# A change to a kernel

A Trainium2 kernel in Tile for eight cores. Each change is traced through the code before it is run; then its result is given, and at the end why.

## The inputs

From the reference program:

~~~python
D_MODEL = 1024
BATCH = 1
SEQ = 256
DEPTH = 1
CHUNK = 64
Q_BLOCK = 128
EPS = 1e-6
D_ATTN = D_MODEL // 2
HEAD_DIM = 64
N_HEADS = D_ATTN // HEAD_DIM
N_IDX_HEADS = 4
IDX_DIM = 64
TOPK_MAX = 256
D_POOL = D_MODEL // 2
POOL_WINDOWS = (2, 4, 8, 16)
N_POOL_GROUPS = len(POOL_WINDOWS)
POOL_GROUP_DIM = D_POOL // N_POOL_GROUPS
N_BRANCH = 2
N_EXPERTS = 32
TOP_K_EXPERTS = 4
D_EXPERT = D_MODEL
SWIGLU_LIMIT = 7.0
SWIGLU_ALPHA = 1.702
_WIDTHS = (D_ATTN, D_ATTN, D_ATTN, N_IDX_HEADS * IDX_DIM, IDX_DIM, N_IDX_HEADS, D_POOL, N_BRANCH * D_MODEL)
D_IN_PROJ = sum(_WIDTHS)
SPLIT_OFFSETS = tuple(int(v) for v in np.cumsum(_WIDTHS)[:-1])
kernel_name = "hybrid_dsa_pool_moe_block"
_drawn_inputs = setup_float32
def setup_float32(seed: int = 0) -> dict:
    key = jax.random.key(0)
    ks = jax.random.split(key, 20)
    f32 = jnp.float32
    nrm = lambda k, shape, s: jax.random.normal(k, shape, f32) * s
    return {
        "x": nrm(ks[0], (BATCH, SEQ, D_MODEL), 1.0),
        "attn_norm_g": 1.0 + nrm(ks[1], (DEPTH, D_MODEL), 0.05),
        "w_in": nrm(ks[2], (DEPTH, D_MODEL, D_IN_PROJ), D_MODEL ** -0.5),
        "q_norm_g": 1.0 + nrm(ks[3], (DEPTH, HEAD_DIM), 0.05),
        "k_norm_g": 1.0 + nrm(ks[4], (DEPTH, HEAD_DIM), 0.05),
        "pool_w": nrm(ks[5], (DEPTH, N_POOL_GROUPS, POOL_GROUP_DIM, POOL_GROUP_DIM), POOL_GROUP_DIM ** -0.5),
        "pool_b": nrm(ks[6], (DEPTH, D_POOL), 0.02),
        "pool_scale": 1.0 + nrm(ks[7], (DEPTH, D_POOL), 0.05),
        "w_branch_attn": nrm(ks[8], (DEPTH, D_ATTN, D_MODEL), D_ATTN ** -0.5),
        "w_branch_pool": nrm(ks[9], (DEPTH, D_POOL, D_MODEL), D_POOL ** -0.5),
        "w_out": nrm(ks[10], (DEPTH, D_MODEL, D_MODEL), D_MODEL ** -0.5),
        "ffn_norm_g": 1.0 + nrm(ks[11], (DEPTH, D_MODEL), 0.05),
        "router_w": nrm(ks[12], (DEPTH, D_MODEL, N_EXPERTS), D_MODEL ** -0.5),
        "router_b": nrm(ks[13], (DEPTH, N_EXPERTS), 0.01),
        "expert_w1": nrm(ks[14], (DEPTH, N_EXPERTS, D_MODEL, 2 * D_EXPERT), D_MODEL ** -0.5),
        "expert_b1": nrm(ks[15], (DEPTH, N_EXPERTS, 2 * D_EXPERT), 0.02),
        "expert_w2": nrm(ks[16], (DEPTH, N_EXPERTS, D_EXPERT, D_MODEL), D_EXPERT ** -0.5),
        "expert_b2": nrm(ks[17], (DEPTH, N_EXPERTS, D_MODEL), 0.02),
    }
def setup_float32(seed=0):
    import zlib
    import numpy as np
    out = dict(_drawn_inputs(seed))
    spreads = {}
    factors = {'q_norm_g': 4.13, 'k_norm_g': 3.072, 'expert_b1': 5.503, 'expert_b2': 6.362}
    for name, (base, spread) in spreads.items():
        noise = np.random.default_rng([zlib.crc32(name.encode()), seed]).standard_normal(out[name].shape)
        drawn = base * np.exp(spread * noise) if base else spread * noise
        out[name] = __import__('jax').numpy.asarray(drawn.astype(out[name].dtype))
    for name, factor in factors.items():
        out[name] = (out[name] * factor).astype(out[name].dtype)
    return out
def setup_inputs():
    return {k: jnp.asarray(v).astype(jnp.bfloat16) for k, v in setup_float32(0).items()}
~~~

## The kernel

This version passes the check below. Parts that the changes do not touch are left out, as marked.

~~~python
import ml_dtypes
import numpy as np
import concourse.bass as bass
from concourse import mybir
from concourse.kernels.custom_comms.mesh import (
    tile_mesh_allgather_device,
    tile_mesh_alltoall_device,
)
F32 = mybir.dt.float32
BF = mybir.dt.bfloat16
F16 = mybir.dt.float16
ACT = mybir.ActivationFunctionType
ALU = mybir.AluOpType
AX = mybir.AxisListType
GROUPS = [list(range(8))]
EIGHT = ("core_a", "core_b", "hbm")
S = 256
D = 1024
CAP = 64
NEG = -1.0e30
ZAP = -3.0e38
RING = 26
AHEAD = 4
def input_shard_spec():
    return {
        "pool_w": (None, ("core_a", "core_b"), None, "hbm"),
        "pool_b": (None, EIGHT),
# ... lines 28 to 36 left out
    }
def _tables():
    t = np.arange(S)
    pool = np.zeros((4, S, S), np.float32)
# ... lines 41 to 46 left out
    pool = np.concatenate([pool[:, 0:128, :], pool[:, 128:256, 128:256]], 2)
    hot = np.zeros((5, 2, 4, CAP), np.float32)
    for e in range(4):
        hot[e, 0, e] = 1.0
        hot[e, 1, e] = 2.0
    hot[4, 0] = 1.0
    one = np.concatenate([np.zeros((1, D)), np.ones((1, D))], 1)
    b16 = ml_dtypes.bfloat16
    return pool.astype(np.float16), hot.reshape(5, -1).astype(b16), one.astype(b16)
def kernel(tc, ins, outs):
    nc = tc.nc
# ... lines 58 to 66 left out
    with (
        tc.tile_pool(name="ring", bufs=RING) as ring,
        tc.tile_pool(name="big", bufs=8) as bigp,
        tc.tile_pool(name="sb", bufs=1) as sb,
        tc.tile_pool(name="tmp", bufs=1) as tmp,
        tc.tile_pool(name="ps", bufs=7, space=bass.MemoryType.PSUM) as psp,
        tc.tile_pool(name="psw", bufs=1, space=bass.MemoryType.PSUM) as pswp,
# ... lines 74 to 76 left out
    ):
        def bank(name):
            return psp.tile([128, 512], F32, name=name, tag="bank")
        def big(shape, dt, name):
            return bigp.tile(shape, dt, name=name, tag="big")
        onesb = sb.tile([128, 384], BF, name="onesb")
        nc.vector.memset(onesb[:], 1.0)
        warm = sb.tile([1, 2], F32, name="warm")
        nc.vector.memset(warm[:], 0.0)
        nc.scalar.activation(warm[:, 1:2], warm[:, 0:1], ACT.Exp)
        pwarm = pswp.tile([128, 512], F32, name="pwarm")
        def keep_warm(n, cols=256):
            for _ in range(n):
                nc.tensor.matmul(
                    pwarm[:, 0:cols], onesb[:, 0:128], onesb[:, 0:cols], start=True, stop=True, skip_group_check=True
                )
        keep_warm(26, 128)
        consts = sb.tile([128, 320], BF, name="consts")
        identb = consts[:, 0:128]
        tri = consts[:, 128:256]
        iota = consts[:, 256:320]
        nc.gpsimd.affine_select(
            out=identb, in_=onesb[:, 0:128], pattern=[[-1, 128]], compare_op=ALU.is_equal, fill=0.0, base=0,
            channel_multiplier=1,
        )
# ... lines 102 to 108 left out
        admb = tmp.tile([32, 512], F32, name="admb", tag="th")
# ... lines 110 to 112 left out
        g1 = sb.tile([128, 8], BF, name="g1")
# ... lines 114 to 117 left out
        widx = sb.tile([128, 8, 324], BF, name="widx")
        nc.sync.dma_start(out=widx[:], in_=win[:, :, 1536:1860])
        wqkvu = sb.tile([128, 8, 320], BF, name="wqkvu")
        uload = tmp.tile([128, 512], BF, name="uload", tag="pn")
        uslab = tmp.tile([128, 4, 2, 128], BF, name="uslab", tag="ln")
        nc.sync.dma_start(
            out=uload[:], in_=win[:, bass.ds(sp_pid, 1), 1860:2372].rearrange("p o c -> p (o c)")
        )
        nc.sync.dma_start(out=wqkvu[:, :, 0:64], in_=win[:, :, bass.ds(sp_pid * 64, 64)])
        nc.sync.dma_start(out=wqkvu[:, :, 64:128], in_=win[:, :, bass.ds(sp_pid * 64 + 512, 64)])
        nc.sync.dma_start(out=wqkvu[:, :, 128:192], in_=win[:, :, bass.ds(sp_pid * 64 + 1024, 64)])
        ptab = sb.tile([128, 384], F16, name="ptab")
        nc.sync.dma_start(
            out=ptab[:], in_=pool_tab[bass.ds(sp_pid // 2, 1), :, :].rearrange("o p t -> p (o t)")
        )
        small = sb.tile([64, 4], BF, name="small")
        poolw = sb.tile([128, 64], BF, name="poolw")
        nc.sync.dma_start(out=poolw[:], in_=ins["pool_w"][0, 0])
        wg = sb.tile([128, 8, 2, 128], BF, name="wg")
        nc.sync.dma_start(
            out=wg[:].rearrange("p k b c -> p k (b c)"),
            in_=win[:, :, bass.ds((sp_pid % 2) * 1024 + (sp_pid // 2) * 256 + 2372, 256)],
        )
        wb = sb.tile([128, 4, 256], BF, name="wb")
        with tc.If(sp_pid % 2 == 0) as even:
            nc.sync.dma_start(out=wb[:], in_=ins["w_branch_attn"][0].rearrange("(p k) c -> p k c", k=4))
        with even.Else():
            nc.sync.dma_start(out=wb[:], in_=ins["w_branch_pool"][0].rearrange("(p k) c -> p k c", k=4))
        wo = sb.tile([128, 8, 256], BF, name="wo")
        nc.sync.dma_start(out=wo[:], in_=ins["w_out"][0].rearrange("(k p) c -> p k c", p=128))
        xown = sb.tile([128, 256], BF, name="xown")
        rw = sb.tile([128, 2, 32], BF, name="rw")
        g2rows = sb.tile([8, 128], BF, name="g2rows")
        rows = sb.tile([1, 32], BF, name="rows")
        rbr = sb.tile([128, 32], BF, name="rbr")
        b1 = sb.tile([5, 2 * D], BF, name="b1")
        b2 = sb.tile([4, D], BF, name="b2")
        hot = sb.tile([5, 2, 4, CAP], BF, name="hot")
        w1 = ins["expert_w1"]
        w2 = ins["expert_w2"]
        stages = [("w1", 0), ("w1", 1), ("w1", 2), ("w1", 3), ("w2", 0), ("w2", 1)]
        stream = [(kind, i, k) for kind, i in stages for k in range(8)]
        chunks = {}
        issued = []
        def load_chunk(key):
            kind, e, k = key
            if kind == "w1":
                t = ring.tile([128, 2, D], BF, name="chunk", tag="chunk")
                for j in range(2):
                    track(nc.sync.dma_start(
                        out=t[:, j, :], in_=w1[0, e, k * 128:(k + 1) * 128, j * D:(j + 1) * D]
                    ))
            else:
                t = ring.tile([128, 2, 4, 256], BF, name="chunk", tag="chunk")
                q, h = k // 2, k % 2
                last = key == stream[-1]
                for lo_k, hi_k in ((0, 2), (2, 3), (3, 4)) if last else ((0, 4),):
                    for j in range(2):
                        load = nc.sync.dma_start(
                            out=t[:, j, lo_k:hi_k],
                            in_=w2[
                                0, 2 * e + j, h * 512 + lo_k * 128:h * 512 + hi_k * 128, q * 256:(q + 1) * 256
                            ].rearrange("(k p) c -> p k c", p=128),
                        )
                        if not last:
                            track(load)
            chunks[key] = t
        def track(i):
            if len(issued) >= AHEAD:
                tc.add_manual_dep(
                    i.ins,
                    issued[-AHEAD].ins.name,
                    mybir.DependencyInfo(mybir.DependencyClass.Sync, mybir.DependencyReason.DATA),
                    reason="keep few weight loads in flight",
                )
            issued.append(i)
        for key in stream[:RING]:
            load_chunk(key)
        identf = sb.tile([128, 128], F32, name="identf")
        ident16 = sb.tile([128, 128], F16, name="ident16")
        identn = sb.tile([32, 32], BF, name="identn")
        fold = sb.tile([128, 48], BF, name="fold")
        pick = sb.tile([128, 48], BF, name="pick")
        onesf = sb.tile([128, 128], F32, name="onesf")
        mhalf = sb.tile([128, 4], F32, name="mhalf")
        nc.gpsimd.memset(mhalf[:], -0.5)
        nc.gpsimd.memset(onesf[:], 1.0)
        g1f = sb.tile([128, 8], F32, name="g1f")
        nc.scalar.copy(g1f[:], g1[:])
        nc.vector.tensor_copy(identf[:], identb)
        hi = big([128, 8, S], BF, "hi")
        lo = big([128, 8, S], BF, "lo")
        ss = sb.tile([128, 2], F32, name="ss")
        junk = tmp.tile([128, D], BF, name="junk", tag="gm")
        pts = []
        for j in range(4):
            pts.append(psp.tile([128, 2, S], BF, name="xT", tag="bank"))
        for a in range(2):
            for k in range(8):
                nc.tensor.transpose(
                    pts[k // 2][:, k % 2, a * 128:(a + 1) * 128],
                    xs[:, a, :].rearrange("p (c k) -> p k c", k=8)[:, k, :],
                    identb,
                )
        for a in range(2):
# ... lines 223 to 225 left out
        msq = sb.tile([128, 2], F32, name="msq")
        rs = sb.tile([128, 2], F32, name="rs")
# ... lines 228 to 231 left out
        tile_mesh_alltoall_device(
            tc, wqkvu[:, :, 192:320], uslab[:].rearrange("p g t c -> p (g t) c"), "R p S f -> S p R f",
            replica_groups=GROUPS, stream="u",
        )
        nc.gpsimd.dma_start(out=small[:, 0:1], in_=ins["q_norm_g"][0].unsqueeze(1))
# ... lines 237 to 251 left out
        own = sb.tile([128, 2, 8, 32], BF, name="own")
        nc.scalar.copy(own[:, 0], hi[:, :, bass.ds(act_pid * 32, 32)])
        diag = tmp.tile([128, 2, 128], F32, name="diag", tag="dg")
        for k in range(8):
# ... lines 256 to 263 left out
        for k in range(8):
            for hl in (hi, lo):
                for c in range(2):
                    nc.tensor.matmul(
                        pik[c * 64:(c + 1) * 64, 0:S], widx[:, k, 256:320], hl[:, k, :], start=n == 0, stop=n == 15,
                        skip_group_check=True,
                    )
                n += 1
# ... lines 272 to 290 left out
        ik = sb.tile([128, S], F32, name="ik")
        nc.scalar.copy(ik[:], pik[:, 0:S])
        iq = sb.tile([128, 2, 32], F32, name="iq")
        nc.vector.tensor_copy(iq[:].rearrange("p a c -> p (a c)"), piq[:, 0:64])
        iw = sb.tile([32, 4], F32, name="iw")
# ... lines 296 to 298 left out
        rsb = sb.tile([128, S], F32, name="rsb_s")
        relu = big([32, 4, S], F32, "relu")
        pd = [bank("pd0"), bank("pd1")]
        for t in range(2):
            for r in range(2):
# ... lines 304 to 307 left out
                nc.scalar.activation(relu[:, 2 * t + r, :], pd[r][0:32, t * S:(t + 1) * S], ACT.Relu)
        nc.scalar.copy(rsb[:], pb[:, 0:S])
        score = sb.tile([32, S], F32, name="score")
        nc.vector.tensor_scalar(score[:], relu[:, 0, :], iw[:, 0:1], None, op0=ALU.mult)
# ... lines 312 to 317 left out
        top8 = sb.tile([32, 8, 8], F32, name="top8")
        for r in range(8):
            nc.vector.max(top8[:, r, :], score[:])
            nc.vector.match_replace(score[:], top8[:, r, :], score[:], ZAP)
        nc.gpsimd.tensor_copy(ident16[:], identb)
        nc.gpsimd.tensor_scalar(identn[:], identb[0:32, 0:32], NEG, 1.0, op0=ALU.mult, op1=ALU.mult)
        nc.gpsimd.memset(fold[:], 0.0)
        nc.gpsimd.memset(pick[:], 0.0)
        nc.gpsimd.tensor_copy(pick[:, 16:32], identb[:, bass.ds(pool_pid * 16, 16)])
        smallf = sb.tile([64, 4], F32, name="smallf")
        nc.gpsimd.tensor_copy(smallf[:], small[:])
        gqk = sb.tile([64, 1], F32, name="gqk")
        nc.gpsimd.tensor_tensor(gqk[:], smallf[:, 0:1], smallf[:, 1:2], op=ALU.mult)
        pbs = sb.tile([64, 1], F32, name="pbs")
        nc.gpsimd.tensor_tensor(pbs[:], smallf[:, 2:3], smallf[:, 3:4], op=ALU.mult)
        qk = sb.tile([128, 2, 2, 64], F32, name="qk")
        v = sb.tile([128, 2, 64], F16, name="v")
        u = sb.tile([128, 2, 128], F16, name="u")
        qs = sb.tile([128, 4], F32, name="qs")
        junk4 = tmp.tile([128, 512], F32, name="junk4", tag="ln")
# ... lines 338 to 354 left out
        qm = sb.tile([128, 4], F32, name="qm")
        nc.gpsimd.tensor_scalar(qm[:], qs[:], 1.0 / 64, 1e-6, op0=ALU.mult, op1=ALU.add)
        qr = sb.tile([128, 4], F32, name="qr")
        qr_done = nc.gpsimd.tensor_tensor(qr[:], qm[:], mhalf[:], op=ALU.pow)
        mask = sb.tile([32, S], BF, name="mask")
        masked = nc.vector.tensor_scalar(mask[:], score[:], ZAP, None, op0=ALU.not_equal)
        tc.add_manual_dep(
            masked.ins,
            qr_done.ins.name,
            mybir.DependencyInfo(mybir.DependencyClass.Sync, mybir.DependencyReason.DATA),
            reason="the key norms come before the mask exchange on Pool",
        )
        with nc.allow_low_precision("each sum has one nonzero term"):
            nc.vector.tensor_reduce(
                fold[:, 16:32], identb.rearrange("p (r c) -> p c r", c=16), axis=AX.X, op=ALU.add
            )
        maskg = big([32, 8, S], BF, "maskg")
        tile_mesh_allgather_device(
            tc, maskg[:], mask[:], "R p f -> S p R f", replica_groups=GROUPS, stream="mask"
        )
        gt = sb.tile([128, 2, S], F32, name="gt")
        pgs = [bank("pg0"), bank("pg1")]
        def gate(b, ks):
            for k in ks:
                for j, hl in enumerate((hi, lo)):
                    nc.tensor.matmul(
                        pgs[b][:, 0:S], wg[:, k, b, :], hl[:, k, :], start=k == 0 and j == 0, stop=k == 7 and j == 1,
                        skip_group_check=True,
                    )
        gate(0, range(0, 4))
        ppl = bank("ppl")
        nc.tensor.matmul(ppl[:, 0:S], u[:, 0, :], ptab[:, 0:S], start=True, stop=False, skip_group_check=True)
        nc.tensor.matmul(ppl[:, 128:S], u[:, 1, :], ptab[:, S:384], start=False, stop=True, skip_group_check=True)
        yp = tmp.tile([128, S], F16, name="yp", tag="yp")
        nc.scalar.copy(yp[:], ppl[:, 0:S])
        gate(0, range(4, 8))
        ppw = bank("ppw")
        nc.tensor.matmul(ppw[0:64, 0:S], poolw[:], yp[:], start=True, stop=True)
        gate(1, range(0, 4))
        pqT = bank("pqT")
# ... lines 395 to 400 left out
        qkT = sb.tile([64, 2, S], F32, name="qkT")
        nc.scalar.mul(qkT[:, 0, :], pqT[0:64, 0:S], gqk[:])
        nc.scalar.copy(qkT[:, 1, :], pqT[0:64, S:2 * S])
        gate(1, range(4, 8))
        ysrc = big([64, 4, 2, S], F16, "ysrc")
# ... lines 406 to 412 left out
        pxo = psp.tile([128, 2, 128], BF, name="pxo", tag="bank")
        for j in range(2):
            nc.tensor.transpose(pxo[:, j, :], xown[:, j * 128:(j + 1) * 128], identb)
        xoT = sb.tile([128, 2, 128], F32, name="xoT")
        nc.scalar.copy(xoT[:], pxo[:])
        prow = bank("prow")
        nc.tensor.matmul(prow[:, 0:32], onesb[0:1, 0:128], rows[:], start=True, stop=True)
        nc.tensor.matmul(prow[:, 32:40], g2rows[:], identb[0:8, 0:8], start=True, stop=True)
        g2t = sb.tile([128, 8], F32, name="g2t")
        nc.scalar.copy(rbr[:], prow[:, 0:32])
        nc.scalar.copy(g2t[:], prow[:, 32:40])
        g2f = sb.tile([128, 2], F32, name="g2f")
        nc.gpsimd.tensor_copy(g2f[:], g2t[:, bass.ds((pool_pid // 2) * 2, 2)])
        rwg = sb.tile([128, 2, 32], F32, name="rwg")
# ... lines 427 to 429 left out
        for a in range(2):
            nc.tensor.matmul(
                pls[a][:, 0:S], qkT[:, 0, a * 128:(a + 1) * 128], qkT[:, 1, :], start=True, stop=False,
                skip_group_check=True,
            )
        keep_warm(10)
        for a in range(2):
            for b in range(4):
                nc.tensor.matmul(
                    pls[a][b * 32:(b + 1) * 32, 0:S], identn[:], maskg[:, a * 4 + b, :], start=False,
                    stop=b == 3, skip_group_check=True,
                )
        ppt = [
            psp.tile([128, 2, 128], F16, name="ppt0", tag="bank"),
            psp.tile([128, 2, 128], F16, name="ppt1", tag="bank"),
        ]
        mx = sb.tile([128, 2], F32, name="mx")
        nmx = sb.tile([128, 2], F32, name="nmx")
        pe = tmp.tile([128, 2, S], F32, name="pe", tag="th")
        sm = sb.tile([128, 2], F32, name="sm")
        rc = sb.tile([128, 2], F32, name="rc")
        pn = tmp.tile([128, 2, S], F16, name="pn", tag="pn")
        pT = sb.tile([128, 2, S], F16, name="pT")
# ... lines 453 to 458 left out
        for a in range(2):
            nc.vector.reciprocal(rc[:, a:a + 1], sm[:, a:a + 1])
            nc.vector.tensor_scalar(pn[:, a], pe[:, a], rc[:, a:a + 1], None, op0=ALU.mult)
            for kb in range(2):
                nc.tensor.transpose(ppt[a][:, kb, :], pn[:, a, kb * 128:(kb + 1) * 128], ident16[:])
            dst = pT[:, :, a * 128:(a + 1) * 128]
            if a == 0:
                nc.scalar.copy(dst, ppt[a][:])
            else:
                nc.vector.tensor_copy(dst, ppt[a][:])
            if a == 0:
                keep_warm(2)
        nc.scalar.activation(gt[:].rearrange("p a c -> p (a c)"), gt[:].rearrange("p a c -> p (a c)"), ACT.Tanh, scale=0.5)
        py = bank("py")
        for kb in range(2):
            nc.tensor.matmul(py[0:64, 0:S], v[:, kb, :], pT[:, kb, :], start=kb == 0, stop=kb == 1)
        nc.scalar.copy(ysrc[:, 0, 0, :], py[0:64, 0:S])
        nc.vector.tensor_copy(ysrc[:, 1, 0, :], ysrc[:, 0, 0, :])
        nc.vector.tensor_copy(ysrc[:, 2, 0, :], ysrc[:, 0, 0, :])
        nc.scalar.copy(ysrc[:, 3, 0, :], ysrc[:, 0, 0, :])
        yg = big([128, 4, S], F16, "yg")
        tile_mesh_alltoall_device(
            tc, yg[:], ysrc[:].rearrange("p i t f -> p (i t) f"), "R (p k) S f -> S (R p) k f", {"k": 4},
            replica_groups=GROUPS, stream="branch",
        )
        keep_warm(24)
# ... lines 485 to 491 left out
        for b in range(2):
            nc.vector.scalar_tensor_tensor(
                mg[:, b, 0], gt[:, b, :], 1.0, pbr[b][:, 0:S], op0=ALU.add, op1=ALU.mult
            )
            nc.scalar.copy(mg[:, b, 1], mg[:, b, 0])
        for b in range(2):
            for i in range(2, 4):
                nc.vector.tensor_copy(mg[:, b, i], mg[:, b, 0])
        mgg = big([128, 8, 2, 128], F16, "mgg")
        tile_mesh_alltoall_device(
            tc, mgg[:], mg[:].rearrange("p b q (a f) -> p b (q a) f", a=2), "R p b S f -> S p R b f",
            replica_groups=GROUPS, stream="merge",
        )
        keep_warm(36)
        mgs = tmp.tile([128, 4, 256], F16, name="mgs", tag="gm")
# ... lines 507 to 518 left out
        x2T = sb.tile([128, 2, 128], F32, name="x2T")
# ... lines 520 to 524 left out
        sqT = tmp.tile([128, 2, 128], F32, name="sqT", tag="dg")
# ... lines 526 to 531 left out
        part = sb.tile([128, 33], F32, name="part")
        nc.vector.tensor_copy(part[:], prl[:, 0:33])
        partg = sb.tile([128, 8, 33], F32, name="partg")
        tile_mesh_allgather_device(
            tc, partg[:], part[:], "R p f -> S p R f", replica_groups=GROUPS, stream="route"
        )
        px = bank("px")
# ... lines 539 to 542 left out
        x2s = tmp.tile([128, 512], BF, name="x2s", tag="pn")[:, 0:256]
        nc.vector.scalar_tensor_tensor(x2s, px[:, 0:S], 0.5, xown[:], op0=ALU.mult, op1=ALU.add)
        x2g = big([128, 8, S], BF, "x2g")
        tile_mesh_allgather_device(
            tc, x2g[:], x2s, "R p f -> S p R f", replica_groups=GROUPS, stream="x2"
        )
        keep_warm(39)
        lv = sb.tile([128, 2, 33], F32, name="lv")
        nc.vector.tensor_reduce(lv[:], partg[:].rearrange("p (q a) f -> p a f q", a=2), axis=AX.X, op=ALU.add)
        ms2 = sb.tile([128, 2], F32, name="ms2")
        nc.vector.tensor_scalar(ms2[:], lv[:, :, 32], 1.0 / D, 1e-6, op0=ALU.mult, op1=ALU.add)
        rs2 = sb.tile([128, 2], F32, name="rs2")
        nc.gpsimd.tensor_tensor(rs2[:], ms2[:], mhalf[:, 0:2], op=ALU.pow)
        lg = sb.tile([128, 2, 32], F32, name="lg")
        v8 = sb.tile([128, 2, 8], F32, name="v8")
        nv = sb.tile([128, 2], F32, name="nv")
        ex = sb.tile([128, 2, 32], F32, name="ex")
        sel = sb.tile([128, 2, 32], F32, name="sel")
        den = sb.tile([128, 2], F32, name="den")
        selown = sb.tile([128, 2, 4], BF, name="selown")
# ... lines 563 to 574 left out
        nc.tensor.matmul(ppos[:, 0:4], tri, selown[:, 0, :], start=True, stop=True)
        nc.tensor.matmul(ppos[:, 4:8], onesb[:, 0:128], selown[:, 0, :], start=True, stop=False)
        nc.tensor.matmul(ppos[:, 4:8], tri, selown[:, 1, :], start=False, stop=True)
        pcnt = bank("pcnt")
        for a in range(2):
            nc.tensor.matmul(pcnt[0:32, 0:4], onesb[:, 0:32], selown[:, a, :], start=a == 0, stop=a == 1)
        pos = sb.tile([128, 8], F32, name="pos")
# ... lines 582 to 585 left out
        P = sb.tile([128, 2, 4, CAP], F16, name="P")
# ... lines 587 to 592 left out
        most = sb.tile([1, 1], F32, name="most")
        nc.vector.reduce_max(most[:], pcnt[0:1, 0:4], axis=AX.X)
        mosti = sb.tile([1, 1], mybir.dt.int32, name="mosti")
        nc.vector.tensor_copy(mosti[:], most[:])
        for a in range(2):
            nc.scalar.activation(ex[:, a, :], lg[:, a, :], ACT.Exp, bias=nv[:, a:a + 1])
            nc.vector.tensor_scalar(sel[:, a, :], lg[:, a, :], v8[:, a, 3:4], None, op0=ALU.is_ge)
        hg = big([128, 8, 4, CAP], BF, "hg")
        pgt = []
        for k2 in range(4):
            pgt.append(bank("pgt"))
        for a in range(2):
            for k2 in range(4):
                for kk in range(2):
                    nc.tensor.matmul(
                        pgt[k2][:, kk * S:(kk + 1) * S], x2g[:, 2 * k2 + a, kk * 128:(kk + 1) * 128],
                        P[:, a].rearrange("p e c -> p (e c)"), start=a == 0 and kk == 0, stop=a == 1,
                        skip_group_check=True,
                    )
        keep_warm(5)
# ... lines 613 to 615 left out
        comb = sb.tile([128, 2, 4], F32, name="comb")
# ... lines 617 to 620 left out
        for k2 in range(4):
            for kk in range(2):
                k = 2 * k2 + kk
                dst = hg[:, k].rearrange("p e c -> p (e c)")
                src = pgt[k2][:, kk * S:(kk + 1) * S]
                if kk == 0:
                    nc.scalar.mul(dst, src, g2t[:, k:k + 1])
                else:
                    nc.vector.tensor_scalar(dst, src, g2t[:, k:k + 1], None, op0=ALU.mult)
        PwT = sb.tile([128, 2, 2, 128], F16, name="PwT")
        def scatter_matrix(pair):
            ppw2 = psp.tile([128, 2, 128], F16, name="ppw2", tag="bank")
            for a in range(2):
                nc.tensor.transpose(ppw2[:, a, :], pw[:, pair, a].rearrange("p e c -> p (e c)"), ident16[:])
            nc.scalar.copy(PwT[:, pair], ppw2[:])
        loaded = [RING]
        act = {}
        ob = big([128, 2, D], BF, "ob")
        ysb = big([128, 4, 2, 256], BF, "ysb")
        hall = big([128, 8, S], BF, "hall")
# ... lines 641 to 644 left out
        def overflow():
            cov = sb.tile([128, 2, 4], F32, name="cov")
            nc.vector.scalar_tensor_tensor(
                cov[:].rearrange("p a e -> p (a e)"), pos[:], CAP - 256.5, comb[:].rearrange("p a e -> p (a e)"),
                op0=ALU.is_ge, op1=ALU.mult,
            )
            drs = sb.tile([128, 2, 128], F16, name="drs")
            for a in range(2):
                nc.vector.tensor_scalar(drs[:, a, :], identb, rs2[:, a:a + 1], None, op0=ALU.mult)
            for k in range(8):
                ph = pwarm
# ... lines 656 to 661 left out
            hgate = tmp.tile([128, 512], F32, name="hgate", tag="gm")
            htanh = tmp.tile([128, 512], F32, name="htanh", tag="th")
            hlin = tmp.tile([128, 512], F32, name="hlin", tag="ln")
            with tc.For_i(0, 4) as e:
                one = bass.ds(e, 1)
                hb = tmp.tile([5, 2, 4, CAP], BF, name="hb", tag="dg")
                for j in range(4):
                    nc.vector.tensor_copy(hb[:, :, j, :], hot[:, :, one, :].rearrange("p t o c -> p (t o) c"))
                with tc.For_i(0, 8) as nn:
# ... lines 671 to 676 left out
                    for h in range(2):
                        c = bass.ds(h * D + nn * 128, 128)
                        nc.tensor.matmul(
                            pg[:, h * S:(h + 1) * S], b1[:, c], hb[:, 0].rearrange("p j c -> p (j c)"),
                            start=h == 0, stop=False, skip_group_check=True,
                        )
                        for k in range(8):
                            nc.tensor.matmul(
                                pg[:, h * S:(h + 1) * S], wbuf[:, k, h, :], hall[:, k, :],
                                start=False, stop=k == 7, skip_group_check=True,
                            )
                    nc.vector.tensor_scalar(hgate[:, 0:S], pg[:, 0:S], 7.0, None, op0=ALU.min)
                    nc.scalar.activation(htanh[:, 0:S], hgate[:, 0:S], ACT.Tanh, scale=0.851)
                    nc.vector.tensor_scalar(hlin[:, 0:S], pg[:, S:2 * S], -6.0, 8.0, op0=ALU.max, op1=ALU.min)
                    nc.vector.tensor_tensor(hlin[:, 0:S], hlin[:, 0:S], hgate[:, 0:S], op=ALU.mult)
                    nc.vector.scalar_tensor_tensor(
                        aall[:, bass.ds(nn, 1), :].rearrange("p o c -> p (o c)"), htanh[:, 0:S], 1.0, hlin[:, 0:S], op0=ALU.add, op1=ALU.mult
                    )
                with tc.For_i(0, 4) as q:
                    c = bass.ds(q * 256, 256)
                    nc.gpsimd.dma_start(
                        out=wbuf[:].rearrange("p k h c -> p k (h c)"),
                        in_=w2[0, one, :, c].rearrange("o (k p) c -> p (o k) c", p=128),
                    )
                    for a in range(2):
                        pq = pwarm
                        nc.tensor.matmul(
                            pq[:, 0:256], hb[0:4, 1, 0:2].rearrange("p j c -> p (j c)"), b2[:, c],
                            start=True, stop=False, skip_group_check=True,
                        )
                        for k in range(8):
                            nc.tensor.matmul(
                                pq[:, 0:256], aall[:, k, a * 128:(a + 1) * 128],
                                wbuf[:, k].rearrange("p h c -> p (h c)"),
                                start=False, stop=k == 7, skip_group_check=True,
                            )
                        dst = yov[:, a, c]
                        nc.vector.scalar_tensor_tensor(
                            dst, pq[:, 0:256], cov[:, a, one], dst, op0=ALU.mult, op1=ALU.add
                        )
        def load_next():
            if loaded[0] < len(stream):
                load_chunk(stream[loaded[0]])
                loaded[0] += 1
        def expert_in(e):
            pgu = [bank("pgate"), bank("plin")]
            for h in range(2):
                for nn in range(8):
                    nc.tensor.matmul(
                        pgu[h][:, nn * CAP:(nn + 1) * CAP], b1[:, h * D + nn * 128:h * D + (nn + 1) * 128],
                        hot[:, 0, e, :], start=nn == 0, stop=False, skip_group_check=True,
                    )
            for k in range(8):
                wt = chunks[("w1", e, k)]
                for h in range(2):
                    for nn in range(8):
                        nc.tensor.matmul(
                            pgu[h][:, nn * CAP:(nn + 1) * CAP], wt[:, h, nn * 128:(nn + 1) * 128], hg[:, k, e, :],
                            start=False, stop=k == 7, skip_group_check=True,
                        )
                load_next()
            gm = tmp.tile([128, 512], F32, name="gm", tag="gm")
            th = tmp.tile([128, 512], F32, name="th", tag="th")
            ln = tmp.tile([128, 512], F32, name="ln", tag="ln")
            at = tmp.tile([128, 512], BF, name="at", bufs=4)
            halves = [slice(0, 256), slice(256, 512)]
            for c in halves:
                nc.vector.tensor_scalar(gm[:, c], pgu[0][:, c], 7.0, None, op0=ALU.min)
                nc.scalar.activation(th[:, c], gm[:, c], ACT.Tanh, scale=0.851)
            for c in halves:
                nc.vector.tensor_scalar(ln[:, c], pgu[1][:, c], -6.0, 8.0, op0=ALU.max, op1=ALU.min)
                nc.vector.tensor_tensor(ln[:, c], ln[:, c], gm[:, c], op=ALU.mult)
                nc.vector.scalar_tensor_tensor(at[:, c], th[:, c], 1.0, ln[:, c], op0=ALU.add, op1=ALU.mult)
            act[e] = at
        def expert_out(pair, q, last=8):
            po = bank("po")
            for j in range(2):
                nc.tensor.matmul(
                    po[j * 64:(j + 1) * 64, 0:256], hot[0:4, 1, 2 * pair + j, :], b2[:, q * 256:(q + 1) * 256],
                    start=True, stop=False, skip_group_check=True,
                )
            for h in range(2):
                wt = chunks[("w2", pair, 2 * q + h)]
                n = min(4, last - 4 * h)
                for kk, j in [(kk, j) for kk in range(n) for j in range(2)]:
                    k = 4 * h + kk
                    nc.tensor.matmul(
                        po[j * 64:(j + 1) * 64, 0:256], act[2 * pair + j][:, k * CAP:(k + 1) * CAP], wt[:, j, kk, :],
                        start=False, stop=k == last - 1, skip_group_check=True,
                    )
                load_next()
            nc.scalar.copy(ob[:, pair, q * 256:(q + 1) * 256], po[:, 0:256])
        aw = wbuf[:].rearrange("p k h c -> p k (h c)")
        def place_tokens():
            pta = psp.tile([128, 2, 128], BF, name="pta", tag="bank")
            for n in range(2):
                for j in range(2):
                    nc.tensor.transpose(
                        pta[j * 64:(j + 1) * 64, n, :], act[2 + j][:, (6 + n) * CAP:(7 + n) * CAP], identb
                    )
            actT = tmp.tile([128, 2, 128], BF, name="actT", tag="yp")
            nc.scalar.copy(actT[:], pta[:])
            for j in range(2):
                paw = bank("paw")
                for n in range(2):
                    nc.tensor.matmul(
                        paw[:, n * S:(n + 1) * S], actT[j * 64:(j + 1) * 64, n, :],
                        PwT[j * 64:(j + 1) * 64, 1].rearrange("p a c -> p (a c)"), start=True, stop=True,
                        skip_group_check=True,
                    )
                dst = aw[:, 2 * j:2 * j + 2, :].rearrange("p k c -> p (k c)")
                if j == 0:
                    nc.scalar.copy(dst, paw[:])
                else:
                    nc.vector.tensor_copy(dst, paw[:])
        def late_rows(pyy, n):
            wt = chunks[("w2", 1, 7)]
            for j in range(2):
                for a in range(2):
                    nc.tensor.matmul(
                        pyy[a][:, 0:256], aw[:, 2 * j + n, a * 128:(a + 1) * 128], wt[:, j, 2 + n, :], start=False,
                        stop=j == 1 and n == 1, skip_group_check=True,
                    )
        def scatter(pyy, pair, q):
            for a in range(2):
                nc.tensor.matmul(
                    pyy[a][:, 0:256], PwT[:, pair, a, :], ob[:, pair, q * 256:(q + 1) * 256],
                    start=False, stop=pair == 1 and q < 3, skip_group_check=True,
                )
        most_tokens = nc.values_load(
            mosti[0:1, 0:1],
            min_val=0, max_val=S,
        )
        with tc.If(most_tokens > CAP, preferred_fallthrough_block=False):
            overflow()
        pw = sb.tile([128, 2, 2, 2, CAP], F16, name="pw")
        combp = sb.tile([128, 2, 4], F32, name="combp")
        nc.vector.tensor_copy(combp[:], comb[:])
        for pair in range(2):
            for a in range(2):
                for j in range(2):
                    e = 2 * pair + j
                    nc.gpsimd.tensor_scalar(
                        pw[:, pair, a, j, :], iota, pos[:, a * 4 + e:a * 4 + e + 1], combp[:, a, e:e + 1],
                        op0=ALU.is_equal, op1=ALU.mult,
                    )
        for e in range(4):
            expert_in(e)
        for pair in range(2):
            scatter_matrix(pair)
        for q in range(4):
            expert_out(0, q)
            if q == 1:
                place_tokens()
        yr = hall[:].rearrange("p k c -> p (k c)")
        fin = sb.tile([128, 256], BF, name="fin")
        fing = aall[:].rearrange("p k c -> p (k c)")
        ysf = ysb[:].rearrange("p q a c -> p (q a c)")
        def exchange(i, q0, q1):
            c = slice(q0 * 512, q1 * 512)
            tile_mesh_alltoall_device(
                tc, yr[:, c], ysf[:, c], "R (S p) f -> S (R p) f", replica_groups=GROUPS, stream="y" + str(i)
            )
        def rows_of(lhs, psum, q, rhs, start, stop):
            for a in range(2):
                nc.tensor.matmul(
                    psum[q * 32:(q + 1) * 32, 0:256], lhs[:, 16 - 16 * a:48 - 16 * a], rhs[a],
                    start=start and a == 0, stop=stop and a == 1, skip_group_check=True,
                )
        def residual(psum, q0, q1):
            for q in range(q0, q1):
                rows_of(pick, psum, q, [x2g[:, 2 * q + a, :] for a in range(2)], True, False)
        def add_up(psum, q0, q1):
            for q in range(q0, q1):
                rows_of(
                    fold, psum, q, [yr[:, (2 * q + a) * 256:(2 * q + a + 1) * 256] for a in range(2)], False, True
                )
        def publish(i, q0, q1):
            c = slice(q0 * 512, q1 * 512)
            tile_mesh_allgather_device(
                tc, fing[:, c].rearrange("p (q f) -> p q f", f=256), fin[q0 * 32:q1 * 32, :],
                "R (q p) f -> S (R p) q f", {"p": 16}, replica_groups=GROUPS, stream="fin" + str(i),
            )
            for q in range(q0, q1):
                nc.sync.dma_start(
                    out=outs[0][0, :, q * 256:(q + 1) * 256].rearrange("(a p) f -> p a f", a=2),
                    in_=fing[:, q * 512:(q + 1) * 512].rearrange("p (a f) -> p a f", a=2),
                )
        def begin(q):
            pyy = [bank("pyy0"), bank("pyy1")]
            for a in range(2):
                nc.tensor.matmul(
                    pyy[a][:, 0:256], identb, yov[:, a, q * 256:(q + 1) * 256], start=True,
                    stop=False, skip_group_check=True,
                )
            scatter(pyy, 0, q)
            return pyy
        def end(pyy, q):
            nc.vector.tensor_copy(ysb[:, q, 0], pyy[0][:, 0:256])
            nc.scalar.copy(ysb[:, q, 1], pyy[1][:, 0:256])
        early = bank("early")
        residual(early, 0, 3)
        pyy = begin(0)
        expert_out(1, 0)
        scatter(pyy, 1, 0)
        end(pyy, 0)
        pyy = begin(1)
        pyy3 = begin(3)
        expert_out(1, 1)
        scatter(pyy, 1, 1)
        end(pyy, 1)
        pyy = begin(2)
        expert_out(1, 2)
        scatter(pyy, 1, 2)
        end(pyy, 2)
        exchange(0, 0, 3)
        expert_out(1, 3, 6)
        late_rows(pyy3, 0)
        scatter(pyy3, 1, 3)
        late_rows(pyy3, 1)
        end(pyy3, 3)
        exchange(1, 3, 4)
        late = bank("late")
        residual(late, 3, 4)
        add_up(early, 0, 3)
        nc.vector.tensor_copy(fin[0:96], early[0:96, 0:256])
        publish(0, 0, 2)
        publish(2, 2, 3)
        add_up(late, 3, 4)
        nc.scalar.copy(fin[96:128], late[96:128, 0:256])
        publish(1, 3, 4)
~~~

## The check

Each version is built for the chip and then run in the instruction-level simulator with its race detector on. The run must end, and the outputs must be finite and agree with the reference within bounds. A version can fail by a data race, a semaphore race, a deadlock, NaN or inf, wrong values, a read of memory that it has not written, or a refusal by the build. The simulator fills memory that was never written with NaN and refuses most reads of bytes that still belong to an earlier tile. Tile gives a tile its slot at its first write; tiles of one tag take their slots in the order in which the code first writes them, while other ready work may be reordered; a deadlock over slots is found when the kernel is built.

## Change 1, to the kernel above

~~~diff
--- before.py
+++ after.py
@@ -170,8 +170,14 @@
             else:
                 t = ring.tile([128, 2, 4, 256], BF, name="chunk", tag="chunk")
                 q, h = k // 2, k % 2
-                last = key == stream[-1]
-                for lo_k, hi_k in ((0, 2), (2, 3), (3, 4)) if last else ((0, 4),):
+                last = key in stream[-2:]
+                if key == stream[-1]:
+                    pieces = ((0, 2), (2, 3), (3, 4))
+                elif last:
+                    pieces = ((0, 2), (2, 4))
+                else:
+                    pieces = ((0, 4),)
+                for lo_k, hi_k in pieces:
                     for j in range(2):
                         load = nc.sync.dma_start(
                             out=t[:, j, lo_k:hi_k],
@@ -748,60 +754,56 @@
                 nc.vector.tensor_tensor(ln[:, c], ln[:, c], gm[:, c], op=ALU.mult)
                 nc.vector.scalar_tensor_tensor(at[:, c], th[:, c], 1.0, ln[:, c], op0=ALU.add, op1=ALU.mult)
             act[e] = at
-        def expert_out(pair, q, last=8):
+        def expert_bias(pair, q):
             po = bank("po")
             for j in range(2):
                 nc.tensor.matmul(
                     po[j * 64:(j + 1) * 64, 0:256], hot[0:4, 1, 2 * pair + j, :], b2[:, q * 256:(q + 1) * 256],
                     start=True, stop=False, skip_group_check=True,
                 )
-            for h in range(2):
-                wt = chunks[("w2", pair, 2 * q + h)]
-                n = min(4, last - 4 * h)
-                for kk, j in [(kk, j) for kk in range(n) for j in range(2)]:
-                    k = 4 * h + kk
+            return po
+        def expert_rows(po, pair, q, k0, k1, last=8):
+            for k in range(k0, k1):
+                wt = chunks[("w2", pair, 2 * q + k // 4)]
+                for j in range(2):
                     nc.tensor.matmul(
-                        po[j * 64:(j + 1) * 64, 0:256], act[2 * pair + j][:, k * CAP:(k + 1) * CAP], wt[:, j, kk, :],
+                        po[j * 64:(j + 1) * 64, 0:256], act[2 * pair + j][:, k * CAP:(k + 1) * CAP], wt[:, j, k % 4, :],
                         start=False, stop=k == last - 1, skip_group_check=True,
                     )
-                load_next()
-            nc.scalar.copy(ob[:, pair, q * 256:(q + 1) * 256], po[:, 0:256])
+                if k % 4 == 3:
+                    load_next()
+            if k1 == last:
+                nc.scalar.copy(ob[:, pair, q * 256:(q + 1) * 256], po[:, 0:256])
+        def expert_out(pair, q):
+            expert_rows(expert_bias(pair, q), pair, q, 0, 8)
         aw = wbuf[:].rearrange("p k h c -> p k (h c)")
         def place_tokens():
-            pta = psp.tile([128, 2, 128], BF, name="pta", tag="bank")
-            for n in range(2):
-                for j in range(2):
-                    nc.tensor.transpose(
-                        pta[j * 64:(j + 1) * 64, n, :], act[2 + j][:, (6 + n) * CAP:(7 + n) * CAP], identb
-                    )
-            actT = tmp.tile([128, 2, 128], BF, name="actT", tag="yp")
+            pta = psp.tile([128, 128], BF, name="pta", tag="bank")
+            for j in range(2):
+                nc.tensor.transpose(pta[j * 64:(j + 1) * 64, :], act[2 + j][:, 7 * CAP:8 * CAP], identb)
+            actT = tmp.tile([128, 128], BF, name="actT", tag="yp")
             nc.scalar.copy(actT[:], pta[:])
+            paw = bank("paw")
             for j in range(2):
-                paw = bank("paw")
-                for n in range(2):
-                    nc.tensor.matmul(
-                        paw[:, n * S:(n + 1) * S], actT[j * 64:(j + 1) * 64, n, :],
-                        PwT[j * 64:(j + 1) * 64, 1].rearrange("p a c -> p (a c)"), start=True, stop=True,
-                        skip_group_check=True,
-                    )
-                dst = aw[:, 2 * j:2 * j + 2, :].rearrange("p k c -> p (k c)")
-                if j == 0:
-                    nc.scalar.copy(dst, paw[:])
-                else:
-                    nc.vector.tensor_copy(dst, paw[:])
-        def late_rows(pyy, n):
+                nc.tensor.matmul(
+                    paw[:, j * S:(j + 1) * S], actT[j * 64:(j + 1) * 64, :],
+                    PwT[j * 64:(j + 1) * 64, 1].rearrange("p a c -> p (a c)"), start=True, stop=True,
+                    skip_group_check=True,
+                )
+            nc.scalar.copy(aw[:, 0:2, :].rearrange("p k c -> p (k c)"), paw[:])
+        def late_rows(pyy):
             wt = chunks[("w2", 1, 7)]
             for j in range(2):
                 for a in range(2):
                     nc.tensor.matmul(
-                        pyy[a][:, 0:256], aw[:, 2 * j + n, a * 128:(a + 1) * 128], wt[:, j, 2 + n, :], start=False,
-                        stop=j == 1 and n == 1, skip_group_check=True,
+                        pyy[a][:, 0:256], aw[:, j, a * 128:(a + 1) * 128], wt[:, j, 3, :], start=False, stop=False,
+                        skip_group_check=True,
                     )
         def scatter(pyy, pair, q):
             for a in range(2):
                 nc.tensor.matmul(
                     pyy[a][:, 0:256], PwT[:, pair, a, :], ob[:, pair, q * 256:(q + 1) * 256],
-                    start=False, stop=pair == 1 and q < 3, skip_group_check=True,
+                    start=False, stop=pair == 1, skip_group_check=True,
                 )
         most_tokens = nc.values_load(
             mosti[0:1, 0:1],
@@ -885,23 +887,27 @@
         expert_out(1, 1)
         scatter(pyy, 1, 1)
         end(pyy, 1)
+        exchange(0, 0, 2)
         pyy = begin(2)
         expert_out(1, 2)
+        po = expert_bias(1, 3)
+        expert_rows(po, 1, 3, 0, 2)
         scatter(pyy, 1, 2)
         end(pyy, 2)
-        exchange(0, 0, 3)
-        expert_out(1, 3, 6)
-        late_rows(pyy3, 0)
+        exchange(1, 2, 3)
+        expert_rows(po, 1, 3, 2, 7, last=7)
+        late_rows(pyy3)
         scatter(pyy3, 1, 3)
-        late_rows(pyy3, 1)
         end(pyy3, 3)
-        exchange(1, 3, 4)
+        exchange(2, 3, 4)
         late = bank("late")
         residual(late, 3, 4)
-        add_up(early, 0, 3)
-        nc.vector.tensor_copy(fin[0:96], early[0:96, 0:256])
+        add_up(early, 0, 2)
+        nc.vector.tensor_copy(fin[0:64], early[0:64, 0:256])
         publish(0, 0, 2)
-        publish(2, 2, 3)
+        add_up(early, 2, 3)
+        nc.vector.tensor_copy(fin[64:96], early[64:96, 0:256])
+        publish(1, 2, 3)
         add_up(late, 3, 4)
         nc.scalar.copy(fin[96:128], late[96:128, 0:256])
-        publish(1, 3, 4)
+        publish(2, 3, 4)
~~~

### Trace

1. The diff, in order.
 - `load_chunk`: the last two w2 chunks are split in pieces, (0,2),(2,4) for `("w2",1,6)` and the old three for `("w2",1,7)`. Both are untracked. Tag "chunk".
 - `expert_out` is split into `expert_bias`, `expert_rows` and a wrapper. Tag "bank", `ob`, `load_next`.
 - `place_tokens`: one act column block (7) instead of two; `pta` [128,128]; `actT` [128,128] under tag "yp"; one `paw` bank for both j; copy into `aw[:, 0:2]`.
 - `late_rows`: `aw[:, j]`, `wt[:, j, 3]`, always stop=False.
 - `scatter`: stop=pair == 1 for every q.
 - Tail: three exchanges (y0, y1, y2), `expert_rows` split at 2 and 7, `fin` copied as 0:64, 64:96, 96:128, publishes renumbered.

2. Chunk loads. `stages` gives 32 w1 keys and 16 w2 keys, so 48; `stream[-2:]` is k=6 and k=7 of pair 1. For k=6: q=3, h=0, rows 0:256 then 256:512. For k=7: q=3, h=1, rows 512:768, 768:896, 896:1024. Both tile the [128,2,4,256] chunk with no gap. Untracked loads lose only the manual edge against `issued[-AHEAD]`; that edge throttles, while the matmuls' reads of `t` still get their dependency from the tile access. Closed.

3. Ring progress. `loaded` starts at 26, leaving 22 loads. `expert_in` calls `load_next` 8 times for each of 4 experts, 32 calls, so everything is loaded during expert 2 (22 = 16 + 6). Calls in `expert_rows` at k%4==3 do nothing. Could moving them starve a chunk? No, since `loaded[0] < len(stream)` is already false.

4. `expert_rows`. Wrapper 0..8: k=0 uses chunk 2q, index 0; k=3 index 3; k=4 chunk 2q+1, index 0; k=7 stop=True and the copy follows. The order k then j equals the old order. Split case q=3: the first call covers k=0,1, `last` 8, no stop and no copy. The second covers k=2..6 with `last=7`: k=6 has stop=True, and `k1 == last` copies `po` to `ob[:,1,768:1024]`. So `ob` has the bias and blocks 0..6, and block 7 is owed by `late_rows`.

5. Do `late_rows` and `place_tokens` give block 7? `act[2+j][:, 448:512]` is [128,64]; its transpose [64,128] lands in `pta` partitions j*64. `actT` then multiplies `PwT[j*64:..., 1]`, giving [128, 256] at `paw[:, j*256:(j+1)*256]`. The copy takes 512 columns into `aw[:, 0:2]`, which is 2×256. `late_rows` reads `aw[:, j, a*128:...]` with `wt[:, j, 3]`, rows 896:1024 of the expert, the matching block. Arithmetic is complete with no double count. `place_tokens` runs after `scatter_matrix(1)`, so `PwT` is written. Values close.

6. The same `place_tokens` matmuls, seen as array tiles. j=0: lhsT `actT[0:64]`, rhs `PwT[0:64]`, K=64 in array rows 0-63. j=1: `actT[64:128]`, rows 64-127. The old code asked `paw = bank("paw")` inside the j loop, so each row tile had its own bank, and only the two n matmuls of one row tile shared a bank. Now `paw = bank("paw")` stands before the loop: j=0 writes columns 0:256 and j=1 columns 256:512 of one 2 KiB bank, both over partitions 0:128, so all four quadrants coincide. Does anything keep them apart?
 - They are adjacent in the TensorE stream: between the j=0 and j=1 matmuls there is only the weight load for rows 64-127, a different row group, which can be pulled ahead.
 - The Trainium skill's TensorE page (Part 3) says matmuls in distinct row groups run concurrently, starting about 4 ns apart. With 256 columns streamed (over 100 ns warm), the two overlap nearly throughout.
 - Disjoint columns do not help: the Trainium skill's PSUM page says different row tiles cannot access one bank at the same time, that software must synchronize them, and that two such writes into one bank × quadrant raise PSUM_COLLISION (seen from 4 fp32 columns upward).
 - Tile gives two TensorE instructions queue order only, and exempts exactly this case from its bank safety. No semaphore or other engine lies between the two; both wait only on the `actT` copy and on `PwT`.
 In-order completion does not separate overlapping writes. The suspicion stands: an unsynchronized conflict in one PSUM bank.

7. Other shared banks, for comparison. In `po`, the K=4 bias sits in row group 0 and the K=128 matmuls cover all rows, so they use overlapping array rows, not disjoint tiles; j picks column tiles at partitions 0 and 64. `pta` transposes have K=128 and differ by column tile. `pd[r]` has one bank per r; the writing lines are left out. The new `paw` is the one printed place where two disjoint row tiles meet in a bank.

8. PSUM slots. Seven "bank" slots. At the fullest: `early` 1, `pyy3` 2, `pyy` of begin(2) 2, `po` of (1,2) 1, `po` of (1,3) 1, total 7. The next tile is `late`, by which time `po` (1,2) has been released by its `ob` copy, which needs nothing from `late`. No cycle.

9. Accumulation in `pyy3`: identity with start=True, `scatter` pair 0, `late_rows`, then `scatter` pair 1 with stop=True. One start per bank, nothing lost. `expert_bias` starts cover quadrants 0-1 and 2-3 separately.

10. Exchanges. y0 sends `ysb` columns 0:1024 after end of q=0 and q=1; y1 sends 1024:1536 after end of q=2; y2 sends 1536:2048. `add_up(early,0,2)` reads `yr` 0:1024, `add_up(early,2,3)` reads 1024:1536, `add_up(late,3,4)` the rest. All received before being read. The collective's inner handling of the extra stream is not printed.

11. `fin` copies. 0:64, 64:96, 96:128 cover all rows; starts 0, 64 and 96 are quadrant starts. The Vector read of `early[0:64]` and the later matmuls into quadrant 2 of that bank are on two engines and are serialized by same-bank tracking. Publishes cover q 0..3 once each.

12. Weighing. Loads, row split, sums, slots and exchanges close. The one fault is `paw`: two row tiles write one bank and the same quadrants back to back with no wait. It occurs in `place_tokens`, called after `expert_out(0, 1)`, before the tail, and does not depend on a rare schedule. Values would be right in a serial model, so the report should be a PSUM bank conflict. The doubt is whether the check models row-tile collisions. Forecast: a data race of the PSUM bank kind.

Verdict before the run: it fails with a data race (chance of passing: 12 in 100).

### Result

The version failed with a data race.

~~~text
concourse.bass_interp.WorkerRaceCondition: Worker process crashed during simulation: 1 (exit code 1), 2 (exit code 1), 3 (exit code 1), 4 (exit code 1), 5 (exit code 1), 6 (exit code 1), 7 (exit code 1), 8 (exit code 1)
Worker 1 raised bass_rust.PsumBankConflict: PSUM bank conflict (core 0): PE WRITE(paw_1916) and the earlier PE WRITE(paw_1916) both use PSUM bank 6, partitions 0-31, and nothing orders them: the earlier instruction is PE instruction #2045 and engine PE is only synchronized with PE instructions through #2043. PSUM collision: two Tensor Engine matmuls from different row tiles (stationary operands at SBUF partitions 0 and 64, tiling mode 64x128) write the same PSUM bank quadrant (partitions 0-127 and 0-127) without ordering. The PE array runs different row tiles of one tiling mode concurrently; o [cut]
Prior Instruction I-1917 :  PE Matmult out=[dt.float32@paw_1916_set:[[512, 128], [1, 256]]] in=[dt.float16@PwT_998_set+256:[[512, 64], [1, 256]], dt.bfloat16@actT_1914_set:[[128, 64], [1, 128]]] start_tensor_calc=True stop_tensor_calc=True tile_size=(64, 128) tile_position=(0, 0) ldweights=False  layer=timed_kernel
Current Instruction I-1918 :  PE Matmult out=[dt.float32@paw_1916_set+256:[[512, 128], [1, 256]]] in=[dt.float16@PwT_998_set+33024:[[512, 64], [1, 256]], dt.bfloat16@actT_1914_set+8192:[[128, 64], [1, 128]]] start_tensor_calc=True stop_tensor_calc=True tile_size=(64, 128) tile_position=(64, 0) ldweights=False  update:S[PE_88]+=2 layer=timed_kernel
Prior Instruction Traceback:
File "kernel.py", line 832, in kernel
place_tokens()
File "kernel.py", line 788, in place_tokens
nc.tensor.matmul(
~~~

## Trying a fix

Step 6 found it: the message's `paw_1916`, PSUM bank 6, takes I-1917 at `tile_position=(0, 0)` and I-1918 at `(64, 0)`, with PE ordered only through #2043, before #2045. The hoisted `paw = bank("paw")` is the fault; each `j` needs its own bank.

~~~diff
--- before.py
+++ after.py
@@ -784,12 +784,12 @@
             actT = tmp.tile([128, 128], BF, name="actT", tag="yp")
             nc.scalar.copy(actT[:], pta[:])
-            paw = bank("paw")
             for j in range(2):
-                nc.tensor.matmul(
-                    paw[:, j * S:(j + 1) * S], actT[j * 64:(j + 1) * 64, :],
+                paw = bank("paw")
+                nc.tensor.matmul(
+                    paw[:, 0:S], actT[j * 64:(j + 1) * 64, :],
                     PwT[j * 64:(j + 1) * 64, 1].rearrange("p a c -> p (a c)"), start=True, stop=True,
                     skip_group_check=True,
                 )
-            nc.scalar.copy(aw[:, 0:2, :].rearrange("p k c -> p (k c)"), paw[:])
+                nc.scalar.copy(aw[:, j, :], paw[:, 0:S])
         def late_rows(pyy):
             wt = chunks[("w2", 1, 7)]
~~~

The two live `paw` tiles take different slots of the seven, so the row tiles write different banks. Each copy fills the 256 columns of `aw[:, j]` that `late_rows` reads. One more bank is needed in `place_tokens`, as before the change, and its copy frees it without waiting for later work. What remains is a second fault hidden behind the crash, perhaps in the third exchange or the split `early` reads; both trace clean, so a pass is likely. Chance of passing: 83 in 100.

The patched version passed the check.

The pass confirms that a bank per `j` ends the reported conflict and shows no second fault in the simulator; the patched version was not run on a chip. The patch cures the fault, since unordered row tiles no longer meet in one bank. It gives up the change's shared `paw` and single copy, and keeps the rest: one column block, split rows, three exchanges.

## Why change 1 failed

The deciding rule is on the Trainium skill's PSUM page: different row tiles must not access one PSUM bank quadrant at the same time, and software must order them. Before the change, a bank for each row tile protected these lines.

A chip would be harmed too. The page reports error 1004 for such writes at 4 or more fp32 columns per matmul, and these have 256. This kernel was not run on a chip.

The trace in hindsight. The forecast of the trace was right, for the right cause, and step 6 decided it. One phrase there is false: "both wait only on the `actT` copy and on `PwT`". The j=0 matmul makes the first write of `paw`, so it also waits for its bank slot to be free; this does not order the pair. The failing run settles the doubt in step 12: the checker does model row-tile collisions. Step 7 left `pd` open and step 10 the collective's inside, both on unprinted code; the patched version passed with both as they were.

To carry over. When a change merges PSUM tiles or moves a bank allocation out of a loop, check the start partitions of each matmul's stationary operand: unordered matmuls from different row tiles of one tiling mode must not write the same quadrants of one bank, even if their columns are disjoint. A bank for each row tile, or a wait between the two, meets the rule.
